# A change to a kernel

A Trainium2 kernel in raw Bass. Each change is traced through the code before it is run; then its result is given, and at the end why.

## The inputs

From the reference program:

~~~python
D_MODEL = 2048
BATCH = 1
SEQ = 256
DEPTH = 2
N_MIXERS = 2
N_S5 = (DEPTH + 1) // 2
N_DSA = DEPTH // 2
S5_GROUP = 16
S5_GROUPS = D_MODEL // S5_GROUP
S5_STATE = 64
DT_MIN = 0.001
DT_MAX = 0.1
N_HEADS = 16
HEAD_DIM = D_MODEL // N_HEADS
IDX_HEADS = 16
IDX_DIM = 64
TOPK_MAX = 256
Q_BLOCK = 128
ROPE_THETA = 10000.0
DSA_IN = 3 * D_MODEL + IDX_HEADS * IDX_DIM + IDX_HEADS + IDX_DIM
D_FF = ((8 * D_MODEL // 3 + 255) // 256) * 256
ALPHA = (2.0 * DEPTH) ** 0.25
BETA = (8.0 * DEPTH) ** -0.25
LN_EPS = 1e-5
kernel_name = "hybrid_s5_dsa_deepnorm_adaln"
_drawn_inputs = setup_inputs
def setup_inputs(seed: int = 0) -> dict:
    key = jax.random.key(seed)
    ks = jax.random.split(key, 24)
    f32 = jnp.float32
    D = D_MODEL
    def nrm(k, shape, scale):
        return jax.random.normal(k, shape, f32) * scale
    x = nrm(ks[0], (BATCH, SEQ, D), 1.0)
    c = nrm(ks[1], (BATCH, D), 1.0)
    positions = (jax.random.randint(ks[2], (BATCH, 1), 0, 4096) + jnp.arange(SEQ)[None, :]).astype(jnp.int32)
    ada_w = nrm(ks[3], (DEPTH, D, 6 * D), 0.1 * D ** -0.5)
    ada_b = nrm(ks[4], (DEPTH, 6 * D), 0.01)
    ln_g = 1.0 + nrm(ks[5], (DEPTH, 2, D), 0.02)
    ln_b = nrm(ks[6], (DEPTH, 2, D), 0.02)
    s5_in_w = nrm(ks[7], (N_S5, D, D), D ** -0.5)
    n_idx = jnp.arange(S5_STATE, dtype=f32)
    s5_a_re = -0.5 * jnp.exp(nrm(ks[8], (N_S5, S5_GROUPS, S5_STATE), 0.05))
    s5_a_im = math.pi * n_idx + nrm(ks[9], (N_S5, S5_GROUPS, S5_STATE), 0.05)
    s5_log_dt = jax.random.uniform(ks[10], (N_S5, S5_GROUPS), f32, math.log(DT_MIN), math.log(DT_MAX))
    s5_b_re = nrm(ks[11], (N_S5, S5_GROUPS, S5_STATE, S5_GROUP), (2 * S5_GROUP) ** -0.5)
    s5_b_im = nrm(ks[12], (N_S5, S5_GROUPS, S5_STATE, S5_GROUP), (2 * S5_GROUP) ** -0.5)
    s5_c_re = nrm(ks[13], (N_S5, S5_GROUPS, S5_GROUP, S5_STATE), S5_STATE ** -0.5)
    s5_c_im = nrm(ks[14], (N_S5, S5_GROUPS, S5_GROUP, S5_STATE), S5_STATE ** -0.5)
    s5_d = nrm(ks[15], (N_S5, D), 1.0)
    s5_glu_w = nrm(ks[16], (N_S5, D, 2 * D), D ** -0.5)
    s5_glu_w = s5_glu_w.at[:, :, :D].multiply(BETA)
    s5_glu_b = nrm(ks[17], (N_S5, 2 * D), 0.01)
    dsa_in_w = nrm(ks[18], (N_DSA, D, DSA_IN), D ** -0.5)
    dsa_out_w = nrm(ks[19], (N_DSA, D, D), BETA * D ** -0.5)
    ffn_w_in = nrm(ks[20], (DEPTH, D, 2 * D_FF), D ** -0.5)
    ffn_w_out = nrm(ks[21], (DEPTH, D_FF, D), BETA * D_FF ** -0.5)
    return {"x": x, "c": c, "positions": positions, "ada_w": ada_w, "ada_b": ada_b,
            "ln_g": ln_g, "ln_b": ln_b, "s5_in_w": s5_in_w, "s5_a_re": s5_a_re, "s5_a_im": s5_a_im,
            "s5_log_dt": s5_log_dt, "s5_b_re": s5_b_re, "s5_b_im": s5_b_im, "s5_c_re": s5_c_re,
            "s5_c_im": s5_c_im, "s5_d": s5_d, "s5_glu_w": s5_glu_w, "s5_glu_b": s5_glu_b,
            "dsa_in_w": dsa_in_w, "dsa_out_w": dsa_out_w, "ffn_w_in": ffn_w_in, "ffn_w_out": ffn_w_out}
def setup_inputs(seed=0):
    import zlib
    import numpy as np
    out = dict(_drawn_inputs(seed))
    spreads = {}
    factors = {'ada_b': 4.95,
     's5_a_re': 64.0,
     's5_a_im': 36.584,
     's5_log_dt': 37.856,
     's5_b_re': 48.496,
     's5_b_im': 51.208,
     's5_c_re': 49.584,
     's5_c_im': 49.576,
     's5_glu_b': 8.0}
    for name, (base, spread) in spreads.items():
        noise = np.random.default_rng([zlib.crc32(name.encode()), seed]).standard_normal(out[name].shape)
        drawn = base * np.exp(spread * noise) if base else spread * noise
        out[name] = __import__('jax').numpy.asarray(drawn.astype(out[name].dtype))
    for name, factor in factors.items():
        out[name] = (out[name] * factor).astype(out[name].dtype)
    return out
~~~

## The kernel

This version passes the check below. Parts that the changes do not touch are left out, as marked.

~~~python
from contextlib import ExitStack
import numpy as np
import concourse.bass as bass
from concourse import mybir
F32 = mybir.dt.float32
F32R = mybir.dt.float32r
I32 = mybir.dt.int32
ALU = mybir.AluOpType
ACT = mybir.ActivationFunctionType
AXX = mybir.AxisListType.X
ds = bass.ds
P = 128
SEQ = 256
TOK = SEQ // P
D = 2048
KT = D // P
DEPTH = 2
HEADS = 16
HD = D // HEADS
IDX_HEADS = 16
# ... lines 21 to 29 left out
NB = 512
UK = 2
RING = 4
CW = 1024
HALVES = D // CW
AW = 512
AU = D // P
VUNITS = HALVES * AU
FRONT = 2 * VUNITS
COLS = 5 * VUNITS
CRING = 8
# ... lines 41 to 47 stand in the diff
STREAM = [(0, 0, 5 * D, 1, None), (G, 1, 2 * D, 0, None), (2 * G, 1, 0, None, 4 * KT), (4 * G, 1, 3 * D, None, 6 * KT),
# ... lines 49 to 55 stand in the diff
C2 = float(np.float32(int((TWO_PI - C1) * 2 ** 21) / 2 ** 21))
C3 = float(np.float32(TWO_PI - C1 - C2))
ROUND = 12582912.0
MASKED = -3.0e38
TAKEN = -3.3e38
UNSEEN = 1.0e30
def shape_constants():
# ... lines 63 to 71 left out
def build(nc, x, c, positions, ada_w, ada_b, ln_g, ln_b, s5_in_w, s5_a_re, s5_a_im, s5_log_dt, s5_b_re, s5_b_im,
          s5_c_re, s5_c_im, s5_d, s5_glu_w, s5_glu_b, dsa_in_w, dsa_out_w, ffn_w_in, ffn_w_out, consts, out):
    ctx = ExitStack()
    with ctx:
        K = 1024
# ... lines 77 to 81 left out
        for name, size in (("xz", 16 * K), ("aT_hi", 16 * K), ("aT_lo", 16 * K), ("w_raw", 16 * K), ("w_hi", 16 * K),
                           ("w_lo", 16 * K), ("hT_hi", 16 * K), ("hT_lo", 16 * K), ("growA", 8 * K), ("growB", 8 * K),
                           ("ada_raw", 16 * K), ("ada_acc", 4 * K), ("brow", 4 * K), ("lnrow", 8 * K), ("stgA", 4 * K),
                           ("stgB", 4 * K), ("uT", 16 * K), ("ident", 512), ("ones", 512), ("parT", 512),
# ... lines 86 to 88 left out
        ctx.enter_context(nc.sbuf_tensor("slab", [P, top[0] // 4], F32))
# ... lines 90 to 99 left out
        w_hi_more = at("w_hi_more", "uT", [P, RING, UK, NB], F32R)
# ... lines 101 to 108 left out
        late_row = at("late_row", "stgB", [P, 2, NB])
# ... lines 110 to 129 left out
        uT = at("uT", "uT", [P, KT, SEQ])
        st = at("st", "w_hi", [P, CHUNKS, 2, 4, 2, 8])
        Btab = [[at(f"B{d}_{ri}_tab", w, [P, KT, P], plus=ri * 8 * K) for ri in range(2)] for d, w in ((0, "aT_hi"), (1, "aT_lo"))]
        Ctab = [[at(f"C{d}_{ri}_tab", "growB", [P, KT, P], plus=(2 * d + ri) * 8 * K) for ri in range(2)] for d in range(2)]
        K0 = at("K0", "lnrow", [P, KT, P])
# ... lines 135 to 196 left out
        PS = [ctx.enter_context(nc.psum_tensor("psA", [P, TOK, NB], F32)),
              ctx.enter_context(nc.psum_tensor("psB", [P, TOK, NB], F32))]
        T = ctx.enter_context(nc.psum_tensor("psT", [P, 2, NB], F32))
        M = ctx.enter_context(nc.psum_tensor("psM", [P, 2, NB], F32))
        def sem(name):
            return ctx.enter_context(nc.semaphore(name))
# ... lines 203 to 208 left out
        rows_read, rows_turned, cols_added = sem("rows_read"), sem("rows_turned"), sem("cols_added")
        col_used, bias_landed, bias_ready = sem("col_used"), sem("bias_landed"), sem("bias_ready")
# ... lines 211 to 213 left out
        glub_landed, sigmoid_done = sem("glub_landed"), sem("sigmoid_done")
# ... lines 215 to 221 left out
        bu_full, bu_read_act, bu_read_dve = sem("bu_full"), sem("bu_read_act"), sem("bu_read_dve")
        rec, y_full, y_read, gelu_done, g_hi, s5_done = (
            sem("rec"), sem("y_full"), sem("y_read"), sem("gelu_done"), sem("g_hi"), sem("s5_done"))
# ... lines 225 to 241 left out
        glu = Run("glu", 4, s5_glu_w[0], (D, 0), ada=[(0, 3, 0)], before="s5")
# ... lines 243 to 262 left out
        unit = turn = hs = aT_parts = norms = 0
# ... lines 264 to 283 left out
        AHEAD = RING - 1
# ... lines 285 to 288 left out
        def next_of(r):
            return None if r is runs[-1] else runs[runs.index(r) + 1]
        slots, tenants, held = [], [], [-1] * (2 * RING)
        for r in runs:
            for i in range(r.n):
                for n in range(r.per):
                    slot = min(range(2 * RING if split(r, i, n // r.units) else RING), key=lambda k: (held[k], -k))
                    slots.append(slot)
                    tenants.append(held[slot])
                    held[slot] = len(slots) - 1
# ... lines 299 to 302 left out
        def ready_at(sent, place, most, end):
            upto = sent
            while upto < end and upto < sent + most and tenants[upto] < place:
                upto += 1
            return range(sent, upto)
        def filled_to(r):
            return r.unit + r.n * r.per if r is s5_in or splits_last(r) else UNITS
# ... lines 310 to 313 left out
        def not_gates(q):
            return sum(streamed(k)[3] is None for k in range(q))
        def ada_at(n, per):
            return [k for k in range(AU) if 1 + k * (per - 5) // AU == n]
        def col_place(a):
            if a < FRONT:
                half, n = divmod(a, VUNITS)
                return n % 2, n // 2, half
            v, n = divmod(a, VUNITS)
            k, half = divmod(n, HALVES)
            return v, k, half
        col_slots = [a % CRING if a < MIXED else CRING // 2 + a % (CRING // 2) for a in range(FRONT)]
# ... lines 326 to 328 left out
        col_slots += STATE_SLOTS
        def col_slot(a):
            return col_slots[a], 16 * col_slots[:a + 1].count(col_slots[a])
        def col_tile(a):
            n = col_slot(a)[0]
            if n >= CRING:
                return col_raw[3][:, n - 8] if n < 12 else col_raw[4][:, n - 12]
            return col_raw[0][:, n] if n < RING else col_raw[n // 2 - 1][:, n % 2]
        def col_tenant(a):
            return max((b for b in range(a) if col_slots[b] == col_slots[a]), default=-1)
# ... lines 339 to 347 stand in the diff
                return 3 * n + 3
            if n < CHUNKS - 1:
                return 3 * LEAD + 6 * (n - LEAD) + 5 + half
            return 3 * LEAD + 6 * (CHUNKS - 1 - LEAD) + 3 * (n - CHUNKS + 2)
        def states_of(n, g):
            bank = input_bank(n, g).rearrange("p (f r c) -> p c r f", f=2, r=2)
            half, f = divmod(2 * n, 8)
            return st[:, :, half, g, :, f:f + 2], bank
# ... lines 356 to 360 left out
        def closes(r):
            return r is runs[-1] or bool(runs[runs.index(r) + 1].before)
        def product(r, i, s):
            if r is s5_in and i + s == 0:
                return r.unit + crossed.index((r.units - 1, 0)) + 1
            return r.unit + i * r.per + (s + 1) * r.units
# ... lines 367 to 370 left out
        def _(sp):
            sp.dma_start(cst[:], consts).then_inc(in_landed, 16)
            sp.dma_start(cdn[0:KT], c.rearrange("b (t p) -> (b t) p", p=P)).then_inc(in_landed, 16)
            sp.dma_start(cdn[KT:2 * KT], s5_d.rearrange("b (t p) -> (b t) p", p=P)).then_inc(in_landed, 16)
            sp.dma_start(parn[0:64], ln_g.rearrange("i j (t p) -> (i j t) p", p=P)).then_inc(in_landed, 16)
            sp.dma_start(parn[64:128], ln_b.rearrange("i j (t p) -> (i j t) p", p=P)).then_inc(in_landed, 16)
            sp.dma_start(a_re[:], s5_a_re[0]).then_inc(in_landed, 16)
            sp.dma_start(a_im[:], s5_a_im[0]).then_inc(in_landed, 16)
            sp.dma_start(ldt[:], s5_log_dt[0].rearrange("(g o) -> g o", o=1)).then_inc(in_landed, 16)
            for row, c0 in ((0, 0), (32, 3 * D)):
                for layer in range(DEPTH):
                    sp.dma_start(biasn[64 * layer + row:64 * layer + row + 32],
                                 ada_b[layer, c0:c0 + 2 * D].rearrange("(a p) -> a p", p=P)).then_inc(bias_landed, 16)
            sp.dma_start(pos_i[:], positions.rearrange("b (a p) -> p (b a)", p=P), allow_slow_non_contiguous=True).then_inc(in_landed, 16)
            def ada_unit(q, k):
                chunk0, layer, c0, _, _ = streamed(q)
                u = q * AU + k
                if u >= ARING:
                    sp.wait_ge(ada_used, u - ARING + 1)
                sp.dma_start(ada_raw[:, k % ARING],
                             ada_w[layer, k * P:(k + 1) * P, c0 + (q - chunk0) * AW:c0 + (q - chunk0 + 1) * AW]
                             ).then_inc(ada_landed[k % ARING], 16)
            def col_unit(a):
                v, k, half = col_place(a)
                c0 = (D, 0, 2 * D, 4 * D, 3 * D)[v] + half * CW
                if col_tenant(a) >= 0:
                    sp.wait_ge(col_used, col_tenant(a) + 1)
                sp.dma_start(col_tile(a), ada_w[0, k * P:(k + 1) * P, c0:c0 + CW]).then_inc(col_landed[col_slot(a)[0]], 16)
            def w_unit(r, i, n):
                s, k = divmod(n, r.units)
                if r is s5_in and i == 0:
# ... lines 402 to 404 left out
                slot = (r.unit + i * r.per + n) % RING
                sp.dma_start(w_raw[:, slot, :, 0:r.width],
                             r.w[row:row + UK * P, col:col + r.width].rearrange("(k p) n -> p k n", p=P)
                             ).then_inc(w_landed[slot], 16)
            sp.dma_start(Bnat[0][:], s5_b_re[0]).then_inc(b_landed, 16)
            sp.dma_start(Bnat[1][:], s5_b_im[0]).then_inc(b_landed, 16)
            for a in range(MIXED):
                col_unit(a)
                if a == 3:
                    for ri, src in ((0, s5_c_re), (1, s5_c_im)):
                        sp.dma_start(Cnat[ri][:], src[0].rearrange("(t g) q n -> (g q) t n", g=8)).then_inc(cm_landed, 16)
                if a == AU:
                    sp.dma_start(xz[:], x.rearrange("b (a p) d -> p (b a) d", p=P)).then_inc(x_landed, 16)
            for n in range(8):
                if n < RING:
                    sp.wait_ge(col_used, MIXED - CRING + n + 1)
                else:
                    sp.wait_ge(w_lo_ready, n - RING + 1)
                w_unit(s5_in, 0, n)
                for a in range(MIXED + sum(beside[:max(0, n - 1)]), MIXED + sum(beside[:n])):
                    col_unit(a)
            for r in runs:
                if r is glu:
                    sp.wait_ge(w_lo_ready, glu.unit)
                    for a in range(FRONT, COLS):
                        if a == FRONT + STATE_UNITS:
# ... lines 431 to 437 stand in the diff
                for i in range(r.n):
# ... lines 439 to 445 stand in the diff
                        elif r is glu and i == 0 and n == r.units - 1:
                            sp.wait_ge(w_lo_ready, u - RING + 2)
                        elif u >= 8 and not (r is glu and i == 0 and n == r.units):
                            sp.wait_ge(w_lo_ready, u - RING + 1)
                        if u >= 8:
                            w_unit(r, i, n)
# ... lines 452 to 458 stand in the diff
                                if k in ada_at(n, r.per) and not (first and n < RING):
                                    ada_unit(q, k)
                                elif first and n == RING and any(k in ada_at(m, r.per) for m in range(RING)):
                                    ada_unit(q, k)
            for n in range(4 * TOK):
                t, chunk = divmod(n, 4)
                sp.wait_ge(out_ready, n + 1)
                sp.dma_start(out.rearrange("b (a p) d -> p (b a) d", p=P)[:, t, chunk * NB:(chunk + 1) * NB],
                             xz[:, t, chunk * NB:(chunk + 1) * NB]).then_inc(out_landed, 16)
            sp.wait_ge(out_landed, 16 * 4 * TOK)
        @block.gpsimd
        def _(pool):
# ... lines 471 to 475 left out
            for ri in range(2):
                nc.gpsimd.memset(Bdiag[ri][:], 0.0).then_inc(constants, 1)
            def load_brow(q):
                chunk0, layer, c0, gate, _ = streamed(q)
                if gate is None:
# ... lines 481 to 483 left out
                c0 += (q - chunk0) * AW
                pool.dma_start(brow[:], ada_b[layer:layer + 1, c0:c0 + AW].to_broadcast([P, AW])).then_inc(brow_landed, 16)
# ... lines 486 to 492 left out
            for r in runs:
                if r.before == "ln":
                    if r.norm == 0:
                        pool.wait_ge(ps_free[1], glu.use[1] + glu.n)
                    if r.norm == 2:
                        pool.wait_ge(idx_full, TOK * IDX_HEADS)
                    for chunk in range(4):
                        load_rows(r.norm, chunk)
                if r is glu:
                    pool.wait_ge(col_used, FRONT + 1)
                    for j in range(4):
                        pool.dma_start(gate_bias[32 * j:32 * j + 32], ada_b[0:1, 2 * D + j * NB:2 * D + (j + 1) * NB].to_broadcast([32, NB])
                                       ).then_inc(gbias_landed, 16)
                    pool.wait_ge(y_full, 4)
                if r is attn_out:
                    pool.wait_ge(w_used, r.unit)
                    nc.gpsimd.memset(causal[:], 1.0).then_inc(const_ready, 1)
                    pool.wait_ge(const_ready, 2)
                    nc.gpsimd.affine_select(out=causal[:], in_=causal[:], compare_op=ALU.is_ge, fill=0.0, base=0,
                                            pattern=[[P, TOK], [-1, SEQ]], channel_multiplier=1).then_inc(constants, 1)
                if not r.ada and r.kind != "glu":
                    continue
                for i in range(r.n):
                    q = chunk_of(r, i)
                    if r.kind == "glu":
                        pool.wait_ge(ps_free[1], r.use[1] + i)
                        for which, c0 in ((0, D), (1, 0)):
                            pool.dma_start(glub[:, which], s5_glu_b[0:1, c0 + i * NB:c0 + (i + 1) * NB].to_broadcast([P, NB])).then_inc(glub_landed, 16)
                    if q is not None:
                        load_brow(q)
            pool.wait_ge(w_used, runs[-1].unit)
# ... lines 524 to 529 left out
        def _(act):
            sent = [0]
            def hi_unit(u):
                act.wait_ge(w_landed[u % RING], (u // RING + 1) * 16)
                if tenants[u] >= 0:
                    act.wait_ge(w_used, tenants[u] + 1)
                elif slots[u] >= RING:
                    act.wait_ge(s5_done, 8)
                nc.scalar.activation(high(u), w_raw[:, u % RING], ACT.Copy).then_inc(w_hi_ready, 1)
                sent[0] = u + 1
            def hi_to(place, most, end):
                for u in ready_at(sent[0], place, most, end):
                    hi_unit(u)
# ... lines 543 to 547 left out
            nc.scalar.activation(csil[:], T[:, 0, 0:KT], ACT.Silu).then_inc(act_prep, 1)
            nc.scalar.activation(dcol[:], T[:, 0, KT:2 * KT], ACT.Copy)
            nc.scalar.activation(modcol[:], T[:, 0, 2 * P:3 * P], ACT.Copy).then_inc(bias_ready, 1)
            nc.scalar.activation(parT[:], T[:, 0, P:2 * P], ACT.Copy).then_inc(act_prep, 1)
# ... lines 552 to 554 left out
            def table(n):
                act.wait_ge(pe_prep, 12 + n if n < 16 else 16 + n)
                tab = (Ctab[0] if n < 8 else Btab[0] if n < 16 else Btab[1])[n % 8 // 4]
                j = n % 4
                nc.scalar.activation(tab[:, 4 * j:4 * j + 4, :], PS[n % 2][:, n // 2 % 2].rearrange("p (j m) -> p j m", m=P),
                                     ACT.Copy).then_inc(act_prep, 1)
            def read_row(half):
                act.wait_ge(col_used, (half + 1) * VUNITS)
                nc.scalar.activation(front_row[:, half], M[:, 0], ACT.Copy).then_inc(rows_read, 1)
# ... lines 564 to 573 left out
            def h_high(g):
                act.wait_ge(T_free, s5_in.hturn + g + 1)
                nc.scalar.activation(hT_hi[:, 4 * g:4 * g + 4], staged[g % 2][:], ACT.Copy).then_inc(h_hi, 1)
# ... lines 577 to 589 left out
            def half_h(r, t, g):
# ... lines 591 to 602 left out
                nc.scalar.activation(hT_hi[:, 4 * g:4 * g + 4, t * P:(t + 1) * P], h32, ACT.Copy).then_inc(h_hi, 1)
            def across(r):
                new = next_of(r)
                finish(r, r.n - 1, 0)
                end = r.unit + r.n * r.per
                hi_to(end - r.units, r.units, end)
                if new is None:
# ... lines 610 to 612 left out
                u = new.unit
                hi_unit(u)
                std(new.norm, 0)
                hi_unit(u + 1)
                half_h(new, 0, 0)
                hi_unit(u + 2)
                half_h(new, 0, 1)
                hi_unit(u + 3)
                half_h(new, 0, 2)
                hi_unit(u + 4)
                half_h(new, 0, 3)
                hi_unit(u + 5)
                std(new.norm, 1)
                hi_unit(u + 6)
                half_h(new, 1, 0)
                hi_unit(u + 7)
                for g in range(1, 4):
                    half_h(new, 1, g)
                hi_to(u + new.units - 1, AHEAD, UNITS)
            def read_T(r, i, k, dst, hi=False):
                act.wait_ge(T_full, r.turn + i * r.turns + (k + 1))
                n = dst.shape[1] if len(dst.shape) > 2 else 1
                src = T[:].rearrange("p a (b t) -> p (a b) t", t=SEQ)
                src = src[:, 0:n] if len(dst.shape) > 2 else src[:, 0]
                ins = nc.scalar.activation(dst, src, ACT.Copy)
                ins.then_inc(T_hi if hi else T_free, 1)
            def gelu(n):
                act.wait_ge(y_read, n + 1)
                part = (uT[:, 8:16, 0:P], uT[:, 0:8, :], uT[:, 8:16, P:2 * P])[n]
                nc.scalar.activation(part, part, ACT.Gelu_apprx_tanh).then_inc(gelu_done, 1)
            def g_high(k):
                act.wait_ge(gelu_done, 2 + k // 4)
                nc.scalar.activation(hT_hi[:, 2 * k:2 * k + 2], uT[:, 2 * k:2 * k + 2], ACT.Copy).then_inc(g_hi, 1)
            def s5():
                act.wait_ge(w_used, glu.unit)
                for n in range(8):
                    act.wait_ge(bu_full, n + 1)
                    for g in range(2 if n < 4 else 4):
                        out_, in_ = states_of(n, g)
                        nc.scalar.activation(out_, in_, ACT.Copy).then_inc(bu_read_act, 1)
                gelu(0)
                act.wait_ge(col_used, FRONT + GROW_UNITS)
                for j in range(4):
                    act.wait_ge(gate_full, j + 1)
# ... lines 657 to 673 stand in the diff
                n = 0
                for t in range(TOK):
                    for h in range(IDX_HEADS):
                        act.wait_ge(idx_full, n + 1)
                        if n >= 2:
                            act.wait_ge(idx_read, n - 1)
                        else:
                            act.wait_ge(w_used, attn_out.unit)
                        nc.scalar.activation(relu[:, n % 2, 0:(t + 1) * P], PS[h % 2][:, h // 2 % 2, 0:(t + 1) * P],
                                             ACT.Relu, scale=IDX_DIM ** -0.5).then_inc(idx_relu, 1)
                        n += 1
                for a in range(TOK * HEADS + 2):
# ... lines 686 to 692 left out
                    if 1 <= a <= TOK * HEADS:
# ... lines 694 to 696 left out
                        nc.scalar.activation(probT[:, b % 2, 0:N], T[:, b % 2, 0:N], ACT.Copy).then_inc(pT_ready, 1)
                    if a >= 5 and a % 4 == 1:
# ... lines 699 to 701 left out
                        nc.scalar.activation(hT_hi[:, h:h + 4, t * P:(t + 1) * P],
                                             M[:, g % 2].rearrange("p (h t) -> p h t", t=P), ACT.Copy).then_inc(o_hi, 1)
            def finish(r, i, s):
                if r.kind in ("u", "v") or (r.kind == "ff" and s == 0):
                    act.wait_ge(w_used, product(r, i, s))
                if r.kind == "u":
                    nc.scalar.activation(stg[s][:], PS[s][:], ACT.Copy).then_inc(ps_free[s], 1)
                if r.kind == "ff" and s == 0:
                    act.wait_ge(ps_free[1], r.use[1] + i)
                    nc.scalar.activation(stg[0][:], PS[0][:], ACT.Silu).then_inc(ps_free[0], 1)
                if r.kind == "glu" and s == 0:
                    act.wait_ge(ps_free[0], r.use[0] + i + 1)
                    nc.scalar.activation(stg[0][:], stg[0][:], ACT.Sigmoid).then_inc(sigmoid_done, 1)
                if r.kind == "v":
                    nc.scalar.activation(v[:, :, cols(i, s)], PS[s][:], ACT.Copy).then_inc(ps_free[s], 1)
            def turned(r, i, s):
                if r.kind == "u":
                    read_T(r, i, s, uT[:, i * 8 + s * 4:i * 8 + s * 4 + 4])
# ... lines 720 to 729 left out
            for r in runs:
# ... lines 731 to 746 left out
                for i in range(r is s5_in, r.n):
                    u = r.unit + i * r.per
                    last = closing(r, i)
# ... lines 750 to 769 left out
        def _(vec):
# ... lines 771 to 777 left out
            def lo_unit(u):
                vec.wait_ge(w_hi_ready, u + 1)
                V.tensor_tensor(low(u), w_raw[:, u % RING], high(u).bitcast(F32), ALU.subtract).then_inc(w_lo_ready, 1)
                sent[0] = u + 1
# ... lines 782 to 885 left out
            for par in range(2):
                rows = slice(64 * par, 64 * par + 64)
# ... lines 888 to 899 left out
            for n in range(8):
                vec.wait_ge(pe_prep, 3 + n + 1)
                ri, p4 = divmod(n, 4)
                bank = PS[n % 2][:, n // 2 % 2].rearrange("p (k g o) -> p k g o", k=4, o=2)
                for par in range(2):
                    rows = slice(64 * par, 64 * par + 64)
# ... lines 906 to 922 left out
            def pairs(tile, wide):
                return tile[:].rearrange("p g a k -> p g (a k)") if wide else tile[:].rearrange("p f (g k) -> p (f g) k", k=2 * GSIZE)
            vec.wait_ge(dve_prep, 13)
            times_lam(pairs(BLdiag[0], True), pairs(BLdiag[1], True), [pairs(b, True) for b in Bdiag], True).then_inc(dve_prep, 1)
# ... lines 927 to 932 left out
            times_lam(pairs(Ctab[1][0], False), pairs(Ctab[1][1], False), [pairs(c, False) for c in Ctab[0]], False, masked).then_inc(dve_prep, 1)
# ... lines 934 to 966 left out
                ins = V.tensor_tensor(stg[1][:, t], PS[1][:, t], other, ALU.add if r.kind == "glu" else ALU.mult)
# ... lines 968 to 993 left out
            def across(r):
# ... lines 995 to 1012 left out
                lo_unit(u)
# ... lines 1014 to 1016 left out
                lo_unit(u + 1)
                half_lo(new, 0, 1)
                lo_unit(u + 2)
                half_finish(r, new.norm, 1)
                lo_unit(u + 3)
                half_lo(new, 0, 2)
                lo_unit(u + 4)
# ... lines 1024 to 1026 left out
                lo_unit(u + 5)
                normalise(1, 1)
                lo_unit(u + 6)
                half_lo(new, 1, 0)
                normalise(1, 2)
                lo_unit(u + 7)
# ... lines 1033 to 1036 left out
                lo_to(u + new.units - 1, AHEAD, UNITS)
# ... lines 1038 to 1046 left out
            def states(slot):
                halves = [h for h in range(2) if 1 <= slot + 1 - LEAD * h < CHUNKS]
                for h in halves:
                    c = slot + 1 - LEAD * h
                    if c > 1:
                        vec.wait_ge(rec, rec_after(h, c - 1))
                    state = st[:, c - 1, h].rearrange("p g r f -> p (g r f)").unsqueeze(1).to_broadcast([P, 2, PAIRS])
                    V.tensor_tensor(prod[:, :, h].rearrange("p w g r f -> p w (g r f)"), state,
                                    lam4[:, :, h].rearrange("p w g r f -> p w (g r f)"), ALU.mult).then_inc(rec, 1)
                for h in halves:
                    c = slot + 1 - LEAD * h
                    vec.wait_ge(rec, rec_after(h, c) - 2 * len(halves))
                    V.tensor_tensor(tmp[:, h], prod[:, :, h, :, 0].rearrange("p w g f -> p g w f"),
                                    prod[:, :, h, :, 1].rearrange("p w g f -> p g w f"), ALU.add).then_inc(rec, 1)
                for h in halves:
                    c = slot + 1 - LEAD * h
                    vec.wait_ge(rec, rec_after(h, c) - len(halves))
# ... lines 1064 to 1070 stand in the diff
                    else:
                        src, tok = T[:, f // 4 % 2, f % 4 * P:(f % 4 + 1) * P], slice(n // 2 * P, (n // 2 + 1) * P)
                    part = uT[:, f, tok].rearrange("p (c j) -> p c j", j=2)
                    ins = V.scalar_tensor_tensor(out=part, in0=part, scalar=dcol[:, f:f + 1],
                                                 in1=src.rearrange("p (j c) -> p c j", j=2), op0=ALU.mult, op1=ALU.add)
                ins.then_inc(y_read, 1)
            def g_low(k):
                vec.wait_ge(g_hi, k + 1)
                V.tensor_tensor(hT_lo[:, 2 * k:2 * k + 2].rearrange("p a t -> p (a t)"), uT[:, 2 * k:2 * k + 2].rearrange("p a t -> p (a t)"),
                                hT_hi[:, 2 * k:2 * k + 2].rearrange("p a t -> p (a t)").bitcast(F32), ALU.subtract).then_inc(s5_done, 1)
            def s5():
                for n in range(4):
                    vec.wait_ge(bu_full, n + 1)
                    for g in range(2, 4):
                        out_, in_ = states_of(n, g)
                        V.tensor_copy(out_, in_).then_inc(bu_read_dve, 1)
                vec.wait_ge(bu_read_dve, 8)
                vec.wait_ge(bu_read_act, 8)
                for slot in range(CHUNKS - 1 + LEAD):
                    if slot == LEAD:
                        vec.wait_ge(bu_read_act, 24)
                    states(slot)
                    if slot == 66:
                        vec.wait_ge(col_used, 3 * VUNITS)
# ... lines 1095 to 1112 stand in the diff
                vec.wait_ge(T_full, r.turn + i * r.turns + (s - 1 if s else -1) if r.kind != "ki" else r.turn)
                vec.wait_ge(rope_ready, r.roped + i * r.blocks + s)
                c0 = IDX_HEADS if r.kind == "ki" else 0
                wide = heads * 2 * half
                for t in range(TOK):
                    at0 = t * half + (0 if table == "h" else 2 * (HD // 2))
                    shape = [P, heads, 2, half]
                    cosb, sinb = (w[:, at0:at0 + half].unsqueeze(1).unsqueeze(1).to_broadcast(shape) for w in (cos_t, sin_t))
                    src = PS[s][:, t, c0:c0 + wide].rearrange("p (h x d) -> p h x d", x=2, d=half)
# ... lines 1122 to 1187 left out
            def finish(r, i, s):
                full = r.use[s] + i + 1
                if r.kind == "z":
# ... lines 1191 to 1194 left out
                    V.tensor_tensor(stg[s][:], PS[s][:], g, ALU.mult).then_inc(ps_free[s], 1)
# ... lines 1196 to 1215 left out
                if r.kind == "ff" and s == 1:
                    vec.wait_ge(ps_free[0], r.use[0] + i + 1)
                    vec.wait_ge(w_used, product(r, i, 1))
                    V.tensor_tensor(stg[1][:], stg[0][:], PS[1][:], ALU.mult).then_inc(ps_free[1], 1)
# ... lines 1220 to 1233 left out
            for r in runs:
# ... lines 1235 to 1252 left out
                for i in range(r is s5_in, r.n):
                    q = chunk_of(r, i)
                    u = r.unit + i * r.per
                    last = closing(r, i)
                    for n in range(r.per):
# ... lines 1258 to 1269 left out
                        if q is not None:
                            for kk in ada_at(n, r.per):
                                ada_unit(q, kk)
                            if n == r.per - 1:
                                store_chunk(q)
                        if n == 3 and last:
                            turned(*last, last[0].blocks - 1)
                        if r.kind == "glu" and n == r.units + 2:
# ... lines 1278 to 1284 left out
        def _(pe):
            MM = nc.tensor.matmul
            def turn_T(full, wait, src):
# ... lines 1288 to 1291 left out
                for t in range(TOK):
                    for j in range(4):
                        ins = nc.tensor.transpose(T[:, j // 2, (j % 2) * SEQ + t * P:(j % 2) * SEQ + (t + 1) * P],
                                                  src(t, j), ident[:])
                ins.then_inc(T_full, 1)
            def sum_chunk(q):
# ... lines 1298 to 1302 left out
                if streamed(q)[3] is not None:
                    ins = MM(M[:, 1], ones[:], ada_acc[:], start=True, stop=True)
                else:
                    for j in range(AW // P):
                        ins = MM(M[:, 1, j:j + 1], ada_acc[:, j * P:(j + 1) * P], ones[:, 0:1], start=True, stop=True)
                ins.then_inc(chunk_summed, 1)
            def col_units(first, end):
                for a in range(first, end, HALVES):
                    v, k, _ = col_place(a)
                    if a < FRONT:
                        if a == VUNITS:
                            pe.wait_ge(rows_read, 1)
                        for w in range(2):
                            pe.wait_ge(col_landed[col_slot(a + w)[0]], col_slot(a + w)[1])
                        for w in range(2):
                            for b in range(2):
                                row = 32 * (2 * w + b)
                                ins = MM(M[row:row + 32, 0], csil[:, k:k + 1].to_broadcast([P, 32]),
                                         col_tile(a + w)[:, b * NB:(b + 1) * NB], start=k == 0, stop=k == AU - 1)
# ... lines 1322 to 1328 stand in the diff
                        pe.wait_ge(col_landed[col_slot(a + half)[0]], col_slot(a + half)[1])
                    for half in range(HALVES):
                        for b in range(2):
                            row = 32 * (2 * half + b)
                            ins = MM(M[row:row + 32, v % 2], csil[:, k:k + 1].to_broadcast([P, 32]),
                                     col_tile(a + half)[:, b * NB:(b + 1) * NB], start=k == 0, stop=k == AU - 1)
                        ins.then_inc(col_used, 1)
            def turn_row(v, bank, row):
                pe.wait_ge(rows_read, v + 1)
# ... lines 1338 to 1342 left out
            def half_turn(r, t, g):
                pe.wait_ge(xn_ready, 4 * TOK * r.norm + 4 * t + g + 1)
                pe.wait_ge(T_free, r.hturn + max(0, 4 * t + g - 1))
                for j in range(4):
                    ins = nc.tensor.transpose(T[:, g % 2, j * P:(j + 1) * P], xz[:, t, g * NB + j * P:g * NB + (j + 1) * P], ident[:])
# ... lines 1348 to 1350 left out
            nc.tensor.transpose(T[:, 0, 0:2 * KT], cdn[:], ident[0:2 * KT, 0:2 * KT])
            pe.wait_ge(bias_landed, 64)
            nc.tensor.transpose(T[:, 0, 2 * P:3 * P], biasn[:], ident[:])
            nc.tensor.transpose(T[:, 0, P:2 * P], parn[:], ident[:]).then_inc(pe_prep, 1)
            pe.wait_ge(act_prep, 3)
            col_units(0, 16)
            pe.wait_ge(dve_prep, 3)
            nc.tensor.transpose(T[:, 1, 0:P], lam_twice[0][:].rearrange("p a n -> p (a n)"), ident[:]).then_inc(pe_prep, 1)
            nc.tensor.transpose(T[:, 1, P:2 * P], lam_twice[1][:].rearrange("p a n -> p (a n)"), ident[:]).then_inc(pe_prep, 1)
            for n in range(8):
                if n >= 4:
                    pe.wait_ge(dve_prep, 6 + n - 4)
                ri, p4 = divmod(n, 4)
                for k in range(4):
                    ins = nc.tensor.transpose(PS[n % 2][:, n // 2 % 2, k * P:(k + 1) * P],
                                              Bbar[ri][:, 4 * p4 + k].rearrange("p a n -> p (a n)"), ident[:])
                ins.then_inc(pe_prep, 1)
                if n % 2:
                    col_units(15 + n, 17 + n)
            def table(n):
                ri, f0 = n // 4 % 2, 4 * (n % 4)
# ... lines 1372 to 1377 left out
                for k in range(4):
                    f = f0 + k
                    src = Cmask[ri][:, f].rearrange("p a n -> p (a n)") if n < 8 else \
# ... lines 1381 to 1387 left out
            turn_row(0, M[:, 1], front_row[:, 0])
            turn_x(s5_in, 0)
            for n in range(4):
                col_units(VUNITS + 2 * n, VUNITS + 2 * n + 2)
# ... lines 1392 to 1394 left out
                for k in range(4):
                    f = 4 * n + k
                    for ri in range(2):
                        ins = MM(PS[n % 2][:, n // 2 % 2, k * P:(k + 1) * P],
                                 Bdiag[ri][:, 4 * f:4 * f + 4].rearrange("p g a k -> p (g a k)"), Ctab[0][ri][:, f],
                                 start=k + ri == 0, stop=k + ri == 4)
                ins.then_inc(pe_prep, 1)
            for n in range(16, 24):
                if n < 20:
                    col_units(8 + 2 * n, 10 + 2 * n)
                table(n)
            def crossing():
                pe.wait_ge(act_prep, 29)
                for n in range(s5_in.per):
                    k, s = crossed[n]
                    if 0 < n < 8:
                        col_units(MIXED + sum(beside[:n - 1]), MIXED + sum(beside[:n]))
                    if n == 2:
                        turn_x(s5_in, 2)
                    if n == 6:
                        pe.wait_ge(cols_added, 2)
                        turn_row(1, M[:, 1], front_row[:, 1])
# ... lines 1417 to 1423 left out
            def inputs(n):
# ... lines 1425 to 1428 left out
                else:
                    pe.wait_ge(bu_read_act, inputs_read(n - 1)[0])
                    pe.wait_ge(bu_read_dve, inputs_read(n - 1)[1])
                for f2 in range(2):
                    f = 2 * n + f2
                    for ri in range(2):
                        for d in range(2):
                            for g in range(4):
                                rows, c0 = slice(32 * g, 32 * g + 32), (2 * f2 + ri) * CHUNKS
                                ins = MM(input_bank(n, g)[:, c0 + d:c0 + CHUNKS], Btab[d][ri][rows, f, :],
# ... lines 1439 to 1471 stand in the diff
                    if j == 2:
# ... lines 1473 to 1483 stand in the diff
                pe.wait_ge(ps_free[0], attn_out.use[0])
                pe.wait_ge(ps_free[1], attn_out.use[1])
                for t in range(TOK):
                    N = (t + 1) * P
                    for h in range(IDX_HEADS):
                        if n >= 4:
                            pe.wait_ge(idx_relu, n - 3)
                        rows = slice(64 * (h % 2), 64 * (h % 2) + 64)
                        MM(PS[h % 2][:, h // 2 % 2, 0:N], qiT[rows, h // 2, t * P:(t + 1) * P], kiT[rows, 0:N],
# ... lines 1493 to 1497 left out
                def logits(a):
# ... lines 1499 to 1502 left out
                    MM(PS[a % 2][:, a // 2 % 2, 0:N], qkT[:, h, t * P:(t + 1) * P], qkT[:, HEADS + h, 0:N],
# ... lines 1504 to 1506 left out
                for a in range(A + 2):
                    if a + 2 < A:
                        logits(a + 2)
                    if 1 <= a <= A:
# ... lines 1511 to 1514 left out
                        for k in range(b // HEADS + 1):
                            ins = nc.tensor.transpose(T[:, b % 2, k * P:(k + 1) * P], prob[:, b % 2, k * P:(k + 1) * P], ident[:])
                        ins.then_inc(pT_full, 1)
                    if a >= 2:
# ... lines 1519 to 1523 left out
                        for k in range(t + 1):
                            ins = MM(M[:, b // 4 % 2, b % 4 * P:(b % 4 + 1) * P], v[:, k, h * P:(h + 1) * P],
# ... lines 1526 to 1540 left out
            def operands(r, i, s, k, t=None):
# ... lines 1542 to 1550 left out
                elif r.before == "ln":
                    pe.wait_ge(h_ready, r.h0 + 4 * (TOK - 1 if t is None else t) + k // 2 + 1)
# ... lines 1553 to 1561 left out
            def across(r):
# ... lines 1563 to 1579 left out
                for t in range(TOK):
                    for k in range(new.units):
# ... lines 1582 to 1587 left out
                        if t == 0:
                            pe.wait_ge(w_lo_ready, new.unit + k + 1)
# ... lines 1590 to 1592 left out
            for r in runs:
# ... lines 1594 to 1599 left out
                for i in range(r is s5_in, r.n):
                    q = chunk_of(r, i)
                    u = r.unit + i * r.per
                    last = closing(r, i)
# ... lines 1604 to 1648 left out
~~~

## The check

Each version is built for the chip and then run in the instruction-level simulator with its race detector on. The run must end, and the outputs must be finite and agree with the reference within bounds. A version can fail by a data race, a semaphore race, a deadlock, NaN or inf, wrong values, a read of memory that it has not written, or a refusal by the build. The simulator fills memory that was never written with NaN and refuses most reads of bytes that still belong to an earlier tile. The race detector takes semaphore waits and drains, with what follows from them, as order. Queue order serves between TensorE's matmuls and transposes, except in the row-tile case below; on another engine it does not order a compute instruction's write after an earlier compute instruction's read, whatever the distance. It also counts as data races, when nothing orders them, two engines on one PSUM bank and 32-partition quadrant, reads included; two matmuls from different row tiles of one tiling mode into one bank and quadrant; and two Pool instructions in which different Q7 cores both read or both write the same 16 partitions, the cores being counted from each operand's start partition. A wait on an engine's compute instruction covers its earlier compute instructions. Most reads of SBUF or PSUM bytes last written under another tensor's name are refused, padding included.

## Change 1, to the kernel above

~~~diff
--- before.py
+++ after.py
@@ -41,7 +41,7 @@
 MIXED = FRONT - AU
 GROW_UNITS = 72
 STATE_UNITS = 80
-STATE_SLOTS = (11, 10, 9, 8, 13, 12, 6, 11, 10, 9, 8, 13, 12, 6, 2, 3)
+STATE_SLOTS = (11, 10, 9, 13, 8, 12, 6, 3) * 2
 TILES = 14
 ARING = 8
 G = D // AW
@@ -49,7 +49,9 @@
           (6 * G, 1, 5 * D, 1, None)]
 CHUNKS = SEQ // 2
 HALF = CHUNKS // 2
-LEAD = 16
+LEAD = 12
+PIECES = ((0, 0, HALF), (1, 0, HALF), (0, HALF, HALF // 2), (1, HALF, HALF // 2), (0, HALF + HALF // 2, HALF // 2),
+          (1, HALF + HALF // 2, HALF // 2))
 PAIRS = GROUPS // 2
 TWO_PI = 6.283185307179586
 C1 = 6.28125
@@ -339,9 +341,12 @@
         def glu_after(n):
             return max(a for a in range(COLS) if col_slots[a] == n) + 1
         def input_bank(n, g):
+            if n > 4:
+                q = 4 * (n - 4) + g
+                return (PS[0], PS[1], T)[q // 2 % 3][:, q % 2]
             return (T, M)[g // 2][:, g % 2] if n % 2 else PS[g // 2][:, g % 2]
         def inputs_read(n):
-            return (2 * n, 2 * n) if n <= 4 else (8 + 4 * (n - 4), 8)
+            return (2 * n, 2 * n) if n < 4 else (10 + 4 * (n - 4), 8)
         def rec_after(half, c):
             n = c - 1 + LEAD * half
             if n < LEAD:
@@ -431,7 +436,7 @@
                             sp.wait_ge(y_full, 2)
                             sp.wait_ge(rec, rec_after(1, HALF + 1))
                         if a == COLS - 8:
-                            for n in range(2):
+                            for n in range(AHEAD):
                                 sp.wait_ge(col_used, glu_after(n))
                                 w_unit(glu, 0, n)
                         col_unit(a)
@@ -439,7 +444,7 @@
                     q = chunk_of(r, i)
                     for n in range(r.per):
                         u = r.unit + i * r.per + n
-                        if r is glu and i == 0 and n < 2:
+                        if r is glu and i == 0 and n < AHEAD:
                             continue
                         if r is glu and i == 0 and n < RING:
                             sp.wait_ge(col_used, glu_after(n))
@@ -452,7 +457,7 @@
                         if q is not None:
                             first = r is glu and i == 0
                             if first and n == RING:
-                                sp.wait_ge(y_full, 4)
+                                sp.wait_ge(y_full, len(PIECES))
                             if i == 1 and n == 0 and r.before == "ln":
                                 sp.wait_ge(w_used, product(r, 0, 0))
                             for k in range(AU):
@@ -657,17 +662,18 @@
                     nc.scalar.activation(grow[:, j * NB:(j + 1) * NB], T[:, j % 2], ACT.Copy).then_inc(gate_done, 1)
                 act.wait_ge(col_used, 4 * VUNITS)
                 nc.scalar.activation(late_row[:, 0], M[:, 1], ACT.Copy).then_inc(rows_read, 1)
-                gelu(1)
                 for n in range(2):
                     hi_unit(glu.unit + n)
-                act.wait_ge(y_full, 4)
+                act.wait_ge(col_used, glu_after(13))
+                hi_unit(glu.unit + 2)
+                act.wait_ge(col_used, 5 * VUNITS)
+                nc.scalar.activation(late_row[:, 1], M[:, 0], ACT.Copy).then_inc(rows_read, 1)
+                gelu(1)
+                act.wait_ge(y_full, len(PIECES))
                 for k in range(4):
                     g_high(k)
-                act.wait_ge(col_used, glu_after(13))
-                hi_unit(glu.unit + 2)
+                hi_unit(glu.unit + 3)
                 gelu(2)
-                act.wait_ge(col_used, 5 * VUNITS)
-                nc.scalar.activation(late_row[:, 1], M[:, 0], ACT.Copy).then_inc(rows_read, 1)
                 for k in range(4, 8):
                     g_high(k)
             def attention():
@@ -1064,7 +1070,7 @@
                     state = st[:, c, h].rearrange("p g r f -> p (g r f)")
                     V.tensor_tensor(state, tmp[:, h].rearrange("p g w f -> p (g w f)"), state, ALU.add).then_inc(rec, 1)
             def skip(n):
-                vec.wait_ge(y_full, (1, 3, 4)[n])
+                vec.wait_ge(y_full, (2, 5, 6)[n])
                 for f in range(0 if n == 1 else 8, 8 if n == 1 else 16):
                     if n == 1:
                         src, tok = PS[f // 4][:, f // 2 % 2, f % 2 * SEQ:(f % 2 + 1) * SEQ], slice(0, SEQ)
@@ -1095,18 +1101,20 @@
                         vec.wait_ge(gbias_landed, 64)
                         V.scalar_tensor_tensor(out=gate_row[:], in0=M[:, 0], scalar=1.0, in1=gate_bias[:], op0=ALU.add, op1=ALU.add
                                                ).then_inc(gate_ready, 1)
-                    if slot == 108:
+                    if slot == 94:
                         skip(0)
                 skip(1)
-                for n in range(2):
+                for n in range(AHEAD):
                     vec.wait_ge(col_used, glu_after(11 - n))
                     lo_unit(glu.unit + n)
                 g_low(0)
                 g_low(1)
-                vec.wait_ge(col_used, glu_after(9))
-                lo_unit(glu.unit + 2)
                 skip(2)
-                for k in range(2, 8):
+                g_low(2)
+                g_low(3)
+                vec.wait_ge(col_used, glu_after(8))
+                lo_unit(glu.unit + 3)
+                for k in range(4, 8):
                     g_low(k)
             def rope(r, i, s, heads, half, table):
                 vec.wait_ge(w_used, product(r, i, s))
@@ -1322,7 +1330,7 @@
                             ins.then_inc(col_used, 1)
                         continue
                     if v == 2 and k == 0:
-                        pe.wait_ge(bu_read_act, inputs_read(8)[0])
+                        pe.wait_ge(bu_read_dve, 8)
                     if v == 4 and k == 0:
                         pe.wait_ge(gate_ready, 1)
                     for half in range(HALVES):
@@ -1439,33 +1447,44 @@
                                          uT[rows, f, d:SEQ - d:2], start=f2 + ri + d == 0,
                                          stop=f2 + ri + d == 3, tile_position=(32 * g, 0))
                 ins.then_inc(bu_full, 1)
-            def outputs(n, between):
-                half, c0 = ((1, 0), (0, 0), (0, HALF), (1, HALF))[n]
+            def outputs(n, between, pairs):
+                half, c0, width = PIECES[n]
+                fresh = n in (0, 1, 3)
+                last = n in (1, 4, 5)
                 def place(f, d):
                     if half:
-                        return T[:, f // 4 % 2, (f % 4 * 2 + d) * HALF:(f % 4 * 2 + d + 1) * HALF]
-                    return PS[f // 4][:, f // 2 % 2, (f % 2 * 2 + d) * CHUNKS + c0:(f % 2 * 2 + d) * CHUNKS + c0 + HALF]
+                        at0 = (f % 4 * 2 + d) * HALF + c0 % HALF
+                        return T[:, f // 4 % 2, at0:at0 + width]
+                    at0 = (f % 2 * 2 + d) * CHUNKS + c0
+                    return PS[f // 4][:, f // 2 % 2, at0:at0 + width]
                 per = 4 if half else 2
                 for f in range(8 * half, 8 * half + 8):
-                    MM(place(f, 1), K0[:, f], uT[:, f, 2 * c0 + 1:2 * (c0 + HALF):2], start=n != 2 and f % per == 0, stop=False)
-                pe.wait_ge(rec, rec_after(half, c0 + HALF - 1))
+                    MM(place(f, 1), K0[:, f], uT[:, f, 2 * c0 + 1:2 * (c0 + width):2], start=fresh and f % per == 0, stop=False)
+                pe.wait_ge(rec, rec_after(half, c0 + width - 1))
                 for f in range(8 * half, 8 * half + 8):
                     for d in range(2):
                         for ri in range(2):
                             for g in range(4):
                                 rows = slice(32 * g, 32 * g + 32)
-                                ins = MM(place(f, d)[rows], Ctab[d][ri][:, f, rows], st[:, c0:c0 + HALF, half, g, ri, f % 8],
-                                         start=False, stop=n != 1 and f % per == per - 1 and d + ri == 2)
-                    if f % 2:
+                                ins = MM(place(f, d)[rows], Ctab[d][ri][:, f, rows], st[:, c0:c0 + width, half, g, ri, f % 8],
+                                         start=False, stop=last and f % per == per - 1 and d + ri == 2)
+                    if f % 2 and f % 8 // 2 < pairs:
                         col_units(between, between + 2)
                         between += 2
                 ins.then_inc(y_full, 1)
             def s5():
                 for n in range(8):
                     inputs(n)
-                col_units(FRONT, FRONT + 56)
-                outputs(0, FRONT + 56)
-                outputs(1, FRONT + 64)
+                    if n == 4:
+                        col_units(FRONT, FRONT + 4)
+                    if n in (5, 6):
+                        col_units(FRONT + 2 * n - 6, FRONT + 2 * n - 4)
+                col_units(FRONT + 8, FRONT + 56)
+                pe.wait_ge(bu_read_act, 24)
+                outputs(0, FRONT + 56, 4)
+                col_units(FRONT + 64, FRONT + 66)
+                outputs(1, FRONT + 66, 4)
+                col_units(FRONT + 74, FRONT + 80)
                 pe.wait_ge(y_read, 1)
                 pe.wait_ge(gate_ready, 1)
                 for j in range(4):
@@ -1473,11 +1492,13 @@
                         pe.wait_ge(gate_done, 2)
                     MM(T[:, j % 2], ident[:, 32 * j:32 * j + 1].to_broadcast([P, P]), gate_row[:], start=True, stop=True
                        ).then_inc(gate_full, 1)
-                col_units(FRONT + 72, FRONT + 76)
-                outputs(2, FRONT + 76)
+                col_units(FRONT + 80, FRONT + 84)
+                outputs(2, FRONT + 84, 0)
                 col_units(FRONT + 84, FRONT + 88)
                 pe.wait_ge(gate_done, 4)
-                outputs(3, FRONT + 88)
+                outputs(3, FRONT + 88, 2)
+                outputs(4, FRONT + 92, 2)
+                outputs(5, FRONT + 96, 0)
             def attention():
                 n = 0
                 pe.wait_ge(T_free, attn_out.turn)
~~~

### Trace

1. Hunks in order.
- `STATE_SLOTS`: slots of the last 16 column units; slot 2 goes out, slot 3 comes twice.
- `LEAD` 16→12 and `PIECES`: six output pieces instead of four.
- `input_bank` and `inputs_read`: PSUM banks for units 5 to 7, and thresholds.
- SP: three glu units sent ahead instead of two; `y_full` wait 4→6 before `ada_raw`.
- ACT `s5`: `hi_unit`, `late_row`, `gelu` and `g_high` reordered, with `hi_unit(glu.unit + 3)` new.
- DVE: `skip` thresholds (2, 5, 6), slot 94, `lo_unit`/`g_low` order.
- PE: `v == 2` waits on `bu_read_dve`; `outputs` takes widths; `s5` interleaves column units.

2. Input banks. Unit 4 uses PS0, PS1. Unit 5 has q=4..7: T, T, PS0, PS0. Unit 6: PS1, PS1, T, T. Unit 7: PS0, PS0, PS1, PS1. `inputs(5)` waits for `inputs_read(4)` = (10, 8): units 0 to 3 read, plus g=0,1 of unit 4, which is PS0. `inputs(6)` waits for 14, so unit 4 and T of unit 5 are read. `inputs(7)` waits for 18, so unit 5 and PS1 of unit 6 are read. Each overwritten bank has been read first. M is last used by unit 3 (g=2,3), read by DVE; `bu_read_dve` 8 closes the column write to `M[row, 0]`.

3. Recurrence with LEAD 12. A single-half slot adds 3 to `rec`, a double one 6. For n=12, half 1: 36+0+6=42, the sixth increment of that slot. The tail, n=127 to 138, adds 3 each. Half 1 starts at slot 12, where `bu_read_act` 24 is awaited. The formulas fit.

4. Column units. PE takes 0..4, 4..6, 6..8, 8..56, 56..64, 64..66, 66..74, 74..80, 80..84, 84..88, 88..92, 92..96 past FRONT. All 96 are used once and in order. Can the wait for `gate_ready` at unit 64 stall? DVE raises it at slot 66, needing `col_used` 96 (unit 32 past FRONT); no cycle. SP holds unit 80 for `y_full` 2 and `rec_after(1, 65)` (slot 76); PE reaches `outputs(1)` on units below 80, so this also moves on.

5. Output pieces. Half 0 writes columns `(f%2*2+d)*128 + c0`, widths 64, 32, 32. Half 1 writes `(f%4*2+d)*64 + c0%64`. Only piece 0 starts the PS banks; pieces 2 and 4 meet clear written-bits in new columns and overwrite, which is the Trainium skill's PSUM rule for an accumulation without the first flag. Piece 3 restarts T after `y_read` 1 and `gate_done` 4. `skip(1)` waits for 5, so half 0 (pieces 0, 2, 4) is complete; `skip(2)` waits for 6. `uT` tokens that `skip(0)` rewrites (0 to 127, f≥8) are not read by pieces 3 and 5, which start at tokens 129 and 193.

6. ACT and DVE order. ACT's hi 0 to 2 need no output of `skip(1)`. `gelu(1)` needs `y_read` 2, which DVE gives before its lo units. `g_high` 0..3 follow `y_full` 6, so the later `st` chunks are free. `hi_unit(glu.unit + 3)` needs `w_raw` slot 3, filled after `glu_after(3)` = 160, reached in `outputs(4)`. Lo 3 follows it, and `skip(2)` precedes ACT's `gelu(2)`. No circle is seen. Slot choice for unit 3 follows units 0 to 2 (lo waits 11, 10, 9, 8). What shares `stgB` with the earlier `late_row[:, 1]` write stands in left-out lines.

7. Which consumers of `y_full` treated 4 as the end? SP was raised to `len(PIECES)`, ACT too, and `skip` was renumbered. Pool's glu block has no hunk: `pool.wait_ge(y_full, 4)` stays. What does it guard? It is followed, for i=0, by `pool.wait_ge(ps_free[1], r.use[1] + i)`, the `glub` loads and `load_brow(q)`, which issues `pool.dma_start(brow[:], ...)`.

8. Where is `brow`? The sizes run growB 8K, ada_raw 16K, ada_acc 4K, brow 4K: offsets 0, 8, 24, 28 KiB from growB. `Ctab[d][ri]` is at growB plus `(2 * d + ri) * 8 * K`, so `Ctab[1][1]` covers 24 to 32 KiB. Each f takes 512 bytes, so `brow` covers exactly f = 8..15 of `Ctab[1][1]`.

9. Who still reads them at `y_full` 4? Four increments mean pieces 0 to 3 are done. `outputs(4)` is half 0 (f 0..7) and does not touch them. `outputs(5)` is (1, 96, 32): it reads `Ctab[d][ri][:, f, rows]` for f = 8..15, d=1, ri=1 included. PE waits only for `rec_after(1, 127)` before it, nothing from Pool.

10. Does another wait hold the DMA? `ps_free[1]` at `glu.use[1] + 0` appears to count frees from runs before glu, since `finish` uses `r.use[s] + i + 1` as the count after i. It therefore does not stand for the S5 outputs. Glu's first chunk is streamed (`ada=[(0, 3, 0)]`, and the first `STREAM` entry has a gate), so `load_brow` has a row to load. Left-out lines 481 to 483 could add a wait, but a brow-reuse wait for the first chunk would concern no S5 output. In the old version four pieces made 4 the end, so the same line sufficed.

11. Consequence: `brow` is written with no order against the reads in `outputs(5)`. If the DMA lands first, those matmuls would also meet bytes under another name, or bias values in place of C-table values. The unordered pair exists on any timing.

12. Weighing: banks, recurrence counts, column order and the ACT/DVE exchange hold on the printed lines. The stale Pool threshold leaves a DMA write against TensorE reads of `Ctab[1][1]`. A data race is the forecast; a refused read of bytes under another tile's name at the same place is the nearest alternative.

Verdict before the run: it fails with a data race (chance of passing: 6 in 100).

### Result

The version failed with a data race.

~~~text
RaceCondition: Single-core race (core 0)
WRITE(glub_73) without proper synchronization with prior op READ(K0_101) which is PE instruction #1738, but this WRITE is only synchronized with PE instructions through #1737. The current op is SDMA packets on SWDGE queue 0 (qPoolDynamic) engines 0,1,2,3,4,5,6,7,8,9,10,11,12,13,14,15 (#4 on engine 0).
Prior Instruction I-14267 :  PE Matmult out=[dt.float32@psA_set+224:[[1024, 128], [1, 32]]] in=[dt.float32@uT_91_set+193:[[4096, 128], [2, 32]], dt.float32@K0_101_set:[[2048, 128], [1, 128]]] start_tensor_calc=False stop_tensor_calc=False tile_size=(128, 128) tile_position=(0, 0) 
Current Instruction I-2974 :  PL DMACopy wait:S[psB_free]>=2 out=[dt.float32@glub_73_set:[[1024, 128], [1, 512]]] in=[dt.float32@in_s5_glu_b_set+2048:[[0, 128], [1, 512]]] queue=qPoolDynamic mode=Copy oob_is_err=True cce_op=AluOpType.bypass single_packet=False ant_dge_precooked=False  update:S[glub_landed]+=16
~~~

## Trying a fix

Step 7 found the stale `pool.wait_ge(y_full, 4)`. Instruction #1738 opens `outputs(4)`: `psA+224` is 128+96, `uT+193` is 2·96+1. The wait covers #1737, and the earlier `psB_free` count 2 adds nothing. Waiting for all six pieces protects `glub` and step 8's `brow`.

~~~diff
--- before.py
+++ after.py
@@ -509,5 +509,5 @@
                         pool.dma_start(gate_bias[32 * j:32 * j + 32], ada_b[0:1, 2 * D + j * NB:2 * D + (j + 1) * NB].to_broadcast([32, NB])
                                        ).then_inc(gbias_landed, 16)
-                    pool.wait_ge(y_full, 4)
+                    pool.wait_ge(y_full, len(PIECES))
                 if r is attn_out:
                     pool.wait_ge(w_used, r.unit)
~~~

The sixth `y_full` increment follows the last matmul of `outputs(5)`, so every read of `K0` and `Ctab` precedes the `glub` and `brow` loads. Those last pieces need the gate bias, which Pool loads before this wait, and nothing that it loads after, so no circle arises. SP and ACT already use the same count. The remaining risk is a second fault in the reordered `late_row` writes or the later glu units, whose neighbours are partly left out. Chance of passing: 84 in 100.

The patched version passed the check.

The pass confirms that Pool's wait for the sixth `y_full` closes the reported race and that no circle follows; the patched version was not run on a chip. The patch cures the fault and gives up only overlap of the `glub` and `brow` loads with pieces 4 and 5. "the earlier `psB_free` count 2" misplaces that wait: `pool.wait_ge(ps_free[1], r.use[1] + i)` stands after the `y_full` wait.

## Why change 1 failed

The deciding rule comes from the code and the message: a wait orders a load only after the increments that it counts. In the passing kernel 4 was the last of four pieces, so the same line covered every `K0` read. The Trainium skill's architecture page calls unsynchronised concurrent access to the same memory a real hazard, so a chip run could be harmed too (not run).

The trace in hindsight. Step 7 decided it: the Pool line left at 4 among raised consumers. The pair followed in steps 8 to 11, `brow` against `Ctab[1][1]` in `outputs(5)`, is not the one reported. The `glub` loads named in step 7 come earlier and meet `K0` in `outputs(4)`; the trace never compared their bytes.

Step 8 is false in "`brow` covers exactly f = 8..15": the DMA fills `brow[:]` with `[P, AW]`, 512 fp32 or 2 KiB, so at offset 28 KiB it covers f = 8..11. Its offsets also assume the unprinted slab layout.

Step 10 was hedged on left-out lines; the message confirms the threshold 2. The patched version's pass supports steps 2 to 6 in the simulator, and its wait for 6 also orders any `brow` pair.

To carry over. When a stage is split into more pieces that each increment a semaphore, look for every wait on that semaphore, on queues the diff does not touch too, and compare each threshold with the count of the last piece that uses the bytes it guards; a wait that guards only earlier pieces, as SP's `y_full` 2, may stay below the new last count. Then list every buffer loaded behind that wait against the tables that the added pieces still read.
